# A change to a kernel

A Trainium2 kernel in Tile for eight cores. Each change is traced through the code before it is run; then its result is given, and at the end why.

## The inputs

From the reference program:

~~~python
D_MODEL = 1024
BATCH = 1
SEQ = 1024
DEPTH = 2
N_META = 16
BLOCK = 128
META_PAD = BLOCK - N_META
RMS_EPS = 1e-6
NEG_INF = -1e30
LRU_WIDTH = D_MODEL // 2
LRU_HEADS = 8
LRU_BLOCK_W = LRU_WIDTH // LRU_HEADS
CONV_W = 4
LRU_C = 8.0
ATT_HEADS = 8
ATT_KV_HEADS = 2
ATT_HEAD_DIM = 64
WINDOW = 128
ROPE_THETA = 500000.0
ROT_DIM = ATT_HEAD_DIM // 4
Q_WIDTH = ATT_HEADS * ATT_HEAD_DIM
KV_WIDTH = ATT_KV_HEADS * ATT_HEAD_DIM
AB_IN_WIDTH = 2 * LRU_WIDTH + Q_WIDTH + 2 * KV_WIDTH
AB_OUT_WIDTH = LRU_WIDTH + Q_WIDTH
SPLIT_AB = (LRU_WIDTH, 2 * LRU_WIDTH, 2 * LRU_WIDTH + Q_WIDTH, 2 * LRU_WIDTH + Q_WIDTH + KV_WIDTH)
RET_HEADS = 4
RET_QK_DIM = D_MODEL // RET_HEADS
RET_V_DIM = 2 * D_MODEL // RET_HEADS
RET_THETA = 10000.0
RET_IN_WIDTH = 6 * D_MODEL
SPLIT_RET = (D_MODEL, 2 * D_MODEL, 4 * D_MODEL)
D_FF = -(-8 * D_MODEL // (3 * 256)) * 256
kernel_name = 'hybrid_rglru_swa_retention_block'
F32 = jnp.float32
~~~

The reference program's inputs, by name, type and shape, before any split over the cores:

~~~text
x: bfloat16 [1, 1024, 1024]
meta_tokens: bfloat16 [16, 1024]
mix_norm_ab: bfloat16 [1, 1024]
ab_w_in: bfloat16 [1, 1024, 1792]
lru_conv_w: bfloat16 [1, 4, 512]
lru_conv_b: bfloat16 [1, 512]
lru_w_a: bfloat16 [1, 8, 64, 64]
lru_b_a: bfloat16 [1, 8, 64]
lru_w_i: bfloat16 [1, 8, 64, 64]
lru_b_i: bfloat16 [1, 8, 64]
lru_lambda: bfloat16 [1, 512]
q_norm: bfloat16 [1, 64]
k_norm: bfloat16 [1, 64]
attn_sinks: bfloat16 [1, 8]
ab_w_out: bfloat16 [1, 1024, 1024]
mix_norm_ret: bfloat16 [1, 1024]
ret_w_in: bfloat16 [1, 1024, 6144]
ret_w_out: bfloat16 [1, 2048, 1024]
ffn_norm: bfloat16 [2, 1024]
ffn_w_gu: bfloat16 [2, 1024, 5632]
ffn_w_down: bfloat16 [2, 2816, 1024]
~~~

## The kernel

This version passes the check below. Parts that the changes do not touch are left out, as marked.

~~~python
from contextlib import ExitStack
import numpy as np
import ml_dtypes
import concourse.bass as bass
import concourse.tile as tile
from concourse import mybir
from concourse.kernels.custom_comms.mesh import (
    tile_mesh_allgather_device,
    tile_mesh_alltoall_device,
)
BF = mybir.dt.bfloat16
F32 = mybir.dt.float32
ACT = mybir.ActivationFunctionType
ALU = mybir.AluOpType
AX = mybir.AxisListType
GROUPS = [list(range(8))]
EPS = 1e-6
T = 1040
OWN = 130
NPBF = ml_dtypes.bfloat16
def input_shard_spec():
    return {}
def _tables():
# ... lines 24 to 27 left out
    for b in range(9):
        rows = np.arange(16) if b == 0 else np.arange(128)
        p = rows if b == 0 else 16 + 128 * (b - 1) + rows
        c, s = np.cos(ang[p]), np.sin(ang[p])
        att[rows, b, 0] = np.concatenate([c, c], -1)
        att[rows, b, 1] = np.concatenate([-s, s], -1)
    f_ret = 10000.0 ** (-np.arange(128) / 128.0)
    ang = f_ret[:, None] * np.concatenate([pos[16:], pos[:16]])[None, :]
    tp = np.concatenate([pos[16:], pos[:16]]) - 520.0
    c, s = np.cos(ang), np.sin(ang)
    ret = np.zeros((4, 128, 2, 2, T), np.float64)
    for h in range(4):
        lg = np.log1p(-(2.0 ** (-5.0 - h)))
        dq = np.exp(lg * tp)
        dk = np.exp(-lg * tp) / 16.0
        ret[h, :, 0, 0], ret[h, :, 0, 1] = c * dq, s * dq
        ret[h, :, 1, 0], ret[h, :, 1, 1] = c * dk, s * dk
    j = np.arange(128)
    cst = np.zeros((128, 512), np.float32)
    cst[:, 0:128] = np.eye(128)
    cst[:, 128:256] = np.where(j[None, :] > j[:, None], 0.0, -1e30)
    cst[:, 256:384] = np.where(j[None, :] <= j[:, None], 0.0, -1e30)
    cst[:, 384:512] = j[:, None] <= j[None, :]
    return att, ret.astype(NPBF), cst.astype(NPBF)
def kernel(tc, ins, outs):
    nc = tc.nc
    att_np, ret_np, cst_np = _tables()
    att_d = nc.inline_tensor(att_np, name="att_tab")
    ret_d = nc.inline_tensor(ret_np, name="ret_tab")
    cst_d = nc.inline_tensor(cst_np, name="cst_tab")
    pid = nc.sync.partition_id()
    pg = nc.gpsimd.partition_id()
    pa = nc.scalar.partition_id()
    es = ExitStack()
    with es:
        _body(tc, nc, ins, outs, att_d, ret_d, cst_d, pid, pg, pa, es)
def _body(tc, nc, ins, outs, att_d, ret_d, cst_d, pid, pg, pa, es):
    es.enter_context(nc.allow_non_contiguous_dma(reason="small parameter loads"))
    cp = es.enter_context(tc.sbuf_pool(name="const", bufs=1))
    wp = es.enter_context(tc.sbuf_pool(name="wring", bufs=1))
    ap = es.enter_context(tc.sbuf_pool(name="act", bufs=1))
    ph0 = ExitStack()
    p0 = ph0.enter_context(tc.sbuf_pool(name="ph0", bufs=1, side="right"))
    pp0 = ph0.enter_context(tc.psum_pool(name="psph0", bufs=1))
    x = ins["x"]
    mt = ins["meta_tokens"]
    wi = ins["ab_w_in"]
    cst = cp.tile([128, 512], BF, name="cst")
    nc.sync.dma_start(cst[:], cst_d[:, :])
    ident, mask, caus = cst[:, 0:128], cst[:, 128:384], cst[:, 384:512]
    wab = p0.tile([128, 8, 320], BF, name="wab")
    kv = pa // 4
    def pload(name, src):
        t = cp.tile([128, 8], BF, name=name + "_b")
        nc.scalar.dma_start(t[:], src.rearrange("(k p) -> p k", p=128))
        return t
    def pconv(name, t):
        f = cp.tile([128, 8], F32, name=name)
        nc.vector.tensor_copy(f[:], t[:])
        return f
    g_ab_b = pload("g_ab", ins["mix_norm_ab"][0, :])
    xm = p0.tile([19, 1024], BF, name="xm")
    nc.sync.dma_start(xm[0:16], mt[:, :])
    nc.sync.dma_start(xm[16:19], x[0, 509:512, :])
    ORDER = (1, 5, 2, 6, 3, 7, 4, 8)
    x_sb = {}
    for b in ORDER:
        x_sb[b] = p0.tile([128, 1024], BF, name="x_sb", tag="x_sb", bufs=4)
    def load_x(b):
        nc.sync.dma_start(x_sb[b][:], x[0, (b - 1) * 128:b * 128, :])
    for (o, off) in ((128, pa * 64 + 1024), (192, kv * 64 + 1536), (256, kv * 64 + 1664),
# ... lines 99 to 103 left out
    qkg_b = cp.tile([128, 128], BF, name="qkg_b")
    nc.sync.dma_start(qkg_b[:, 0:64], ins["q_norm"][0, :].partition_broadcast(128))
    nc.sync.dma_start(qkg_b[:, 64:128], ins["k_norm"][0, :].partition_broadcast(128))
    att_t = p0.tile([128, 9, 2, 16], F32, name="att_t")
    nc.sync.dma_start(att_t[:], att_d[:, :, :, :])
    vec_b = cp.tile([128, 9], BF, name="vec_b")
    wbd = cp.tile([128, 2, 128], BF, name="wbd")
# ... lines 111 to 121 left out
    for b in ORDER[2:]:
        load_x(b)
    g_f0_b = pload("g_f0", ins["ffn_norm"][0, :])
    g_rt_b = pload("g_rt", ins["mix_norm_ret"][0, :])
    g_f1_b = pload("g_f1", ins["ffn_norm"][1, :])
    xo = p0.tile([128, 1024], BF, name="xo")
    nc.sync.dma_start(xo[:], x[0, bass.ds(pid * 128, 128), :])
    xom = p0.tile([2, 1024], BF, name="xom")
    nc.sync.dma_start(xom[:], mt[bass.ds(pid * 2, 2), :])
    def wchunk():
        return wp.tile([128, 4096], BF, name="wchunk", tag="w8", bufs=13)
    ab_out = []
    wo = ins["ab_w_out"]
    for c in range(2):
        t = wchunk()
        v = t[:].rearrange("p (r n) -> p r n", r=4)
        nc.sync.dma_start(v[0:64], wo[0, c * 256:(c + 1) * 256, :].rearrange("(r p) n -> p r n", p=64))
        nc.sync.dma_start(v[64:128], wo[0, 512 + c * 256:512 + (c + 1) * 256, :].rearrange("(r p) n -> p r n", p=64))
        ab_out.append(v)
    def load_ffn(l):
        gu, dn = [], []
        src = ins["ffn_w_gu"][l].rearrange("(k p) n -> p k n", p=128)
        for c in range(11):
            t = wchunk()
            v = t[:].rearrange("p (k n) -> p k n", k=8)
            nc.sync.dma_start(v[:, :, 0:256], src[:, :, c * 256:(c + 1) * 256])
            nc.sync.dma_start(v[:, :, 256:512], src[:, :, 2816 + c * 256:2816 + (c + 1) * 256])
            gu.append(v)
        src = ins["ffn_w_down"][l].rearrange("(k p) n -> p k n", p=128)
        for c in range(6):
            t = wchunk()
            n = 4 if c < 5 else 2
            v = t[:].rearrange("p (k n) -> p k n", k=4)
            for i in range(0, n, 2):
                nc.sync.dma_start(v[:, i:i + 2], src[:, c * 4 + i:c * 4 + i + 2, :])
            dn.append(v)
        return gu, dn
    gu0, dn0 = load_ffn(0)
    rw = ins["ret_w_in"][0].rearrange("(k p) n -> p k n", p=128)
    hd = pid // 2
    rot = cp.tile([128, 2, 2, T], BF, name="rot")
    nc.sync.dma_start(rot[:], ret_d[bass.ds(hd, 1), :, :, :, :].rearrange("o p a b t -> p (o a) b t"))
    wqk = wchunk()[:].rearrange("p (k n) -> p k n", k=8)
    nc.sync.dma_start(wqk[:, :, 0:256], rw[:, :, bass.ds(hd * 256, 256)])
    nc.sync.dma_start(wqk[:, :, 256:512], rw[:, :, bass.ds(hd * 256 + 1024, 256)])
    wv = wchunk()[:].rearrange("p (k n) -> p k n", k=8)
    nc.sync.dma_start(wv[:, :, 0:256], rw[:, :, bass.ds(pid * 256 + 2048, 256)])
    wg = []
    for c in range(4):
        v = wchunk()[:].rearrange("p (k n) -> p k n", k=8)
        for i in range(2):
            nc.sync.dma_start(v[:, 4 * i:4 * i + 4], rw[:, 4 * i:4 * i + 4, 4096 + c * 512:4096 + (c + 1) * 512])
        wg.append(v)
    wro = []
    rsrc = ins["ret_w_out"][0].rearrange("(k p) n -> p k n", p=128)
    for c in range(4):
        v = wchunk()[:].rearrange("p (k n) -> p k n", k=4)
        for i in range(0, 4, 2):
            nc.sync.dma_start(v[:, i:i + 2], rsrc[:, c * 4 + i:c * 4 + i + 2, :])
        wro.append(v)
    gu1, dn1 = load_ffn(1)
    g_ab = pconv("g_ab", g_ab_b)
    W = p0.tile([128, 8, 448], BF, name="W")
    for k in range(8):
        nc.vector.tensor_scalar(W[:, k, 128:320], wab[:, k, 128:320], g_ab[:, k:k + 1], None, ALU.mult)
    for k in range(8):
        nc.vector.scalar_tensor_tensor(W[:, k, 320:448], wab[:, k, 128:256], g_ab[:, k:k + 1], W[:, k, 128:256], ALU.mult, ALU.subtract)
    for k in range(8):
        nc.gpsimd.tensor_scalar(W[:, k, 0:128], wab[:, k, 0:128], g_ab[:, k:k + 1], None, ALU.mult)
    qkg = cp.tile([128, 128], F32, name="qkg")
    nc.vector.tensor_copy(qkg[:], qkg_b[:])
    idf = cp.tile([128, 128], F32, name="idf")
    nc.vector.tensor_copy(idf[:], ident)
    ones = cp.tile([128, 128], BF, name="ones")
    nc.vector.memset(ones[:], 1.0)
    mhalf = cp.tile([128, 8], F32, name="mhalf")
    nc.vector.memset(mhalf[:], -0.5)
    eps_t = cp.tile([128, 1], F32, name="eps_t")
    nc.vector.memset(eps_t[:], EPS)
    vec = cp.tile([128, 9], F32, name="vec")
    hb = cp.tile([128, 2], F32, name="hb")
    nsink = cp.tile([128, 1], F32, name="nsink")
    sp = cp.tile([128, 8], F32, name="sp")
    ch = cp.tile([128, 2], F32, name="ch")
    dg = cp.tile([128, 4, 128], BF, name="dg")
    def params():
        nc.vector.tensor_copy(vec[:], vec_b[:])
        nc.vector.tensor_scalar(hb[:], vec[:, 1:3], 0.5, None, ALU.mult)
# ... lines 210 to 226 left out
    NL = 528
    y = ap.tile([128, 8, OWN], BF, name="y")
    hT = ap.tile([128, 8, OWN], F32, name="hT")
    xr = p0.tile([128, 3 + NL], BF, name="xr")
    nc.gpsimd.memset(xr[:, 0:19], 0.0)
    gb = p0.tile([128, NL], F32, name="gb", tag="gbhs")
    v_sb = p0.tile([128, 9, 64], BF, name="v_sb")
    qT = p0.tile([64, T], F32, name="qT")
    kT = p0.tile([64, T], F32, name="kT")
    xT = p0.tile([128, 9, 8, 128], BF, name="xT")
    xc = p0.tile([128, NL], BF, name="xc")
    th_a = p0.tile([128, NL], F32, name="th_a")
    th_i = p0.tile([128, NL], BF, name="th_i")
    a_t = p0.tile([128, NL], F32, name="a_t")
    m_t = p0.tile([128, NL], F32, name="m_t")
    gel = p0.tile([128, NL], BF, name="gel")
    def pst(shape, dt=F32, tag="pt", bufs=2):
        return pp0.tile(shape, dt, name="psb", tag=tag, bufs=bufs)
    def project(blocks, P):
        nb = len(blocks)
        b0 = blocks[0][0]
        qk = p0.tile([128, 2, 2, 64], F32, name="qk", tag="qk", bufs=2)
        st = p0.tile([128, 2, 2], F32, name="st", tag="st%d" % b0)
        for bi, (b, src) in enumerate(blocks):
            junk = p0.tile([128, 1024], BF, name="junk", tag="junk", bufs=1)
# ... lines 252 to 265 left out
        Q = P if b0 else 16
        n2 = nb * 2
        qf = qk[0:Q, 0:nb].rearrange("p b a d -> p (b a) d")
        sq = p0.tile([128, 4, 64], F32, name="sq", tag="sq", bufs=2)
        qr = p0.tile([128, 4], F32, name="qr", tag="qr", bufs=2)
# ... lines 271 to 276 left out
        r2 = p0.tile([128, 2, 2, 16], F32, name="r2", tag="r2", bufs=2)
        qv = qk[0:Q, 0:nb]
        bstep = 1 if nb == 1 else blocks[1][0] - b0
        def tab(i, lo, hi):
            t = att_t[0:Q, b0:b0 + (nb - 1) * bstep + 1:bstep, i, lo:hi]
            return t.unsqueeze(2).to_broadcast([Q, nb, 2, hi - lo])
# ... lines 283 to 299 left out
        for bi, (b, src) in enumerate(blocks):
# ... lines 301 to 303 left out
        rb = p0.tile([128, 2, 128], F32, name="rb", tag="rb", bufs=2)
# ... lines 305 to 315 left out
    def scores(blocks):
        nb = len(blocks)
        meta = blocks[0] == 0
        P = 16 if meta else 128
        asm = p0.tile([128, 5, 2], F32, name="asm", tag="asm", bufs=3)
        p_t = p0.tile([128, 2, 272], BF, name="p_t", tag="p_t", bufs=2)
        S, Ws = [], []
        for i, b in enumerate(blocks):
# ... lines 324 to 326 left out
            if meta:
                W_ = 16
                nc.tensor.matmul(sps[0:16, 0:16], ident[0:16, 0:16], mask[0:16, 128:144], start=True, stop=False, skip_group_check=True)
                nc.tensor.matmul(sps[0:16, 0:16], qT[:, 0:16], kT[:, 0:16], start=False, stop=True, skip_group_check=True)
            else:
                m0 = 128 if b == 1 else 0
                k0 = q0 if b == 1 else q0 - 128
                W_ = 16 + 256 - m0
# ... lines 335 to 342 left out
        A = asm[0:P, :, 0:nb]
# ... lines 344 to 349 left out
    def values(state):
        blocks, Ws, p_t = state
        nb = len(blocks)
        meta = blocks[0] == 0
        P = 16 if meta else 128
        pT = p0.tile([128, 2, 2, 128], BF, name="pT", tag="pT", bufs=2)
        pTm = p0.tile([16, 2, 128], BF, name="pTm", tag="pTm", bufs=2)
# ... lines 357 to 380 left out
    def lru(c0, c1):
        n = c1 - c0
        pt = pst([128, 512])
# ... lines 384 to 396 left out
        w0 = p0.tile([128, 272], F32, name="w0", tag="w0", bufs=1)
        for (p_, d0) in (((0, 64), c0), ((64, 128), max(c0, 16))):
# ... lines 399 to 405 left out
            nc.gpsimd.tensor_tensor(gel[sl, d0:c1], u_, g_, ALU.mult)
    def xblk(b):
        return (b, x_sb[b][:])
    project([(0, xm[:, :])], 19)
    params()
    project([xblk(1), xblk(5)], 128)
    s0 = scores([0])
# ... lines 413 to 428 left out
    hs = p0.tile([128, NL], F32, name="hs", tag="gbhs")
# ... lines 430 to 432 left out
    h0e = p0.tile([128, 1], F32, name="h0e")
# ... lines 434 to 446 left out
    for k in range(8):
        nc.tensor.transpose(tp[:, k, 0:2], xom[:, k * 128:(k + 1) * 128], ident[0:2, 0:2])
    nc.vector.tensor_copy(hT[:, :, 128:130], tp[:, :, 0:2])
    yall = ap.tile([128, 8, OWN], BF, name="yall")
    tile_mesh_alltoall_device(tc, yall[:], y[:], replica_groups=GROUPS)
    ph0.close()
    p1 = es.enter_context(tc.sbuf_pool(name="ph1", bufs=1, side="right", reuse_waits="tile"))
    pp = es.enter_context(tc.psum_pool(name="psph1", bufs=1))
    def ps(shape, dt=F32, tag="ps", bufs=7):
        return pp.tile(shape, dt, name="psb", tag=tag, bufs=bufs)
    g_f0, g_rt, g_f1 = pconv("g_f0", g_f0_b), pconv("g_rt", g_rt_b), pconv("g_f1", g_f1_b)
    sqt = p1.tile([128, 8, OWN], BF, name="sqt")
    def residual(d, pt, n, scale, gain, hg):
        if scale is not None:
            tmp = p1.tile([128, OWN], F32, name="rtmp", tag="rtmp", bufs=2)
            nc.vector.tensor_tensor(tmp[:, 0:n], pt, scale[:, 0:n], ALU.mult)
            nc.vector.tensor_tensor(hT[:, d, 0:n], hT[:, d, 0:n], tmp[:, 0:n], ALU.add)
        else:
            nc.vector.tensor_tensor(hT[:, d, 0:n], hT[:, d, 0:n], pt, ALU.add)
        nc.scalar.mul(hg[:, d, 0:n], hT[:, d, 0:n], gain[:, d:d + 1])
        nc.scalar.activation(sqt[:, d, 0:n], hT[:, d, 0:n], ACT.Square)
    def rstd(n, name):
        pt = ps([128, 512])
        for k in range(8):
            nc.tensor.matmul(pt[:, 0:n], ones[:], sqt[:, k, 0:n], start=(k == 0), stop=(k == 7))
        rs = p1.tile([128, OWN], F32, name=name)
        nc.scalar.activation(rs[:, 0:n], pt[:, 0:n], ACT.Sqrt, scale=1.0 / 1024, bias=eps_t[:])
        nc.vector.reciprocal(rs[:, 0:n], rs[:, 0:n])
        return rs
    def hidden(hg, rsf, gu, n):
        hid = p1.tile([128, 22, OWN], BF, name="hid", tag="hid", bufs=1)
        rs = None
        for c in range(11):
            pgt, put = ps([128, 2, 256]), ps([128, 2, 256])
            for (dst, o) in ((pgt, 0), (put, 256)):
                for i in range(2):
                    for k in range(8):
                        nc.tensor.matmul(dst[:, i, 0:n], gu[c][:, k, o + i * 128:o + (i + 1) * 128], hg[:, k, 0:n], start=(k == 0), stop=(k == 7))
            if rs is None:
                rs = rsf()
            gs = p1.tile([128, 2, OWN], F32, name="gs", tag="gsr", bufs=2)
            nc.vector.tensor_tensor(gs[:, :, 0:n], pgt[:, :, 0:n], rs[:, 0:n].unsqueeze(1).to_broadcast([128, 2, n]), ALU.mult)
            sg = p1.tile([128, 2, OWN], BF, name="sg", tag="sg", bufs=2)
            nc.scalar.activation(sg[:, :, 0:n], gs[:, :, 0:n], ACT.Silu)
            nc.vector.tensor_tensor(hid[:, 2 * c:2 * c + 2, 0:n], sg[:, :, 0:n], put[:, :, 0:n], ALU.mult)
        return hid, rs
    hg0 = p1.tile([128, 8, OWN], BF, name="hg0", tag="hg0")
    for d in range(8):
        pt = ps([128, 512])
        for r in range(8):
            nc.tensor.matmul(pt[:, 0:OWN], ab_out[r // 4][:, r % 4, d * 128:(d + 1) * 128], yall[:, r, :], start=(r == 0), stop=(r == 7))
        residual(d, pt[:, 0:OWN], OWN, None, g_f0, hg0)
    hid, rs0 = hidden(hg0, lambda: rstd(OWN, "rs0"), gu0, OWN)
    hgr = p1.tile([128, 8, OWN], BF, name="hgr")
    hall = [p1.tile([128, 8, 2, OWN], BF, name="hall%d" % i, tag="big%d" % i) for i in range(4)]
    for d in range(8):
        pt = ps([128, 512])
        for k in range(22):
            nc.tensor.matmul(pt[:, 0:OWN], dn0[k // 4][:, k % 4, d * 128:(d + 1) * 128], hid[:, k, :], start=(k == 0), stop=(k == 21))
        residual(d, pt[:, 0:OWN], OWN, rs0, g_rt, hgr)
        if d % 2 == 1:
            tile_mesh_allgather_device(tc, hall[d // 2][:].rearrange("p r k t -> p r (k t)"),
                                       hgr[:, d - 1:d + 1, :].rearrange("p k t -> p (k t)"),
                                       "R p f -> S p R f", replica_groups=GROUPS)
    rsr = rstd(OWN, "rsr")
    rall = p1.tile([128, 8, OWN], F32, name="rall", tag="tA")
    tile_mesh_allgather_device(tc, rall[:], rsr[:], "R p f -> S p R f", replica_groups=GROUPS)
    hm = p1.tile([128, 8, 16], BF, name="hm")
    for i in range(4):
        nc.vector.tensor_copy(hm[:, 2 * i:2 * i + 2].rearrange("p k (r t) -> p r k t", t=2), hall[i][:, :, :, 128:130])
    sgT = p1.tile([128, 16, 128], BF, name="sgT")
    def gate(c):
        pt = ps([128, 4, 128])
        for i in range(4):
            for k in range(8):
                nc.tensor.matmul(pt[:, i, :], wg[c][:, k, i * 128:(i + 1) * 128], hgr[:, k, 0:128], start=(k == 0), stop=(k == 7))
        gs = p1.tile([128, 4, 128], F32, name="gsr", tag="gsr", bufs=2)
        nc.vector.tensor_tensor(gs[:], pt[:], rsr[:, 0:128].unsqueeze(1).to_broadcast([128, 4, 128]), ALU.mult)
        nc.scalar.activation(sgT[:, c * 4:c * 4 + 4, :], gs[:], ACT.Silu)
    gate(0)
    gate(1)
    rx = rall[:, :, 0:128]
    rm = rall[:, :, 128:130]
    r2x = p1.tile([128, 8, OWN], F32, name="r2x", tag="tB")
    nc.vector.tensor_tensor(r2x[:], rall[:], rall[:], ALU.mult)
    for a in range(2):
        src = rall if a == 0 else r2x
        for i in range(2):
            nc.vector.tensor_tensor(rot[:, a, i, 0:1024].rearrange("p (r t) -> p r t", r=8), rot[:, a, i, 0:1024].rearrange("p (r t) -> p r t", r=8), src[:, :, 0:128], ALU.mult)
            nc.vector.tensor_tensor(rot[:, a, i, 1024:T].rearrange("p (r t) -> p r t", r=8), rot[:, a, i, 1024:T].rearrange("p (r t) -> p r t", r=8), src[:, :, 128:130], ALU.mult)
    qkr = p1.tile([128, 2, 2, T], BF, name="qkr")
    for (s0, ns, d0, n) in ((0, 8, 1024, 16), (0, 4, 0, 512), (4, 4, 512, 512)):
        for a in range(2):
            raw = p1.tile([128, 2, 512], BF, name="raw", tag="raw", bufs=2)
            for hh in range(2):
                pt = ps([128, 512])
                for k in range(8):
                    nc.tensor.matmul(pt[:, 0:n], wqk[:, k, a * 256 + hh * 128:a * 256 + (hh + 1) * 128],
                                     hm[:, k, :] if n == 16 else hall[k // 2][:, s0:s0 + ns, k % 2, 0:128], start=(k == 0), stop=(k == 7))
                nc.scalar.copy(raw[:, hh, 0:n], pt[:, 0:n])
            u = p1.tile([128, 2, 512], BF, name="u", tag="u", bufs=2)
            cs, sn = rot[:, a, 0, d0:d0 + n], rot[:, a, 1, d0:d0 + n]
            q1, q2 = raw[:, 0, 0:n], raw[:, 1, 0:n]
            nc.vector.tensor_tensor(u[:, 0, 0:n], q2, sn, ALU.mult)
            nc.vector.tensor_tensor(u[:, 1, 0:n], q1, sn, ALU.mult)
            nc.vector.tensor_tensor(q1, q1, cs, ALU.mult)
            nc.vector.tensor_tensor(q2, q2, cs, ALU.mult)
            nc.vector.tensor_tensor(qkr[:, a, 0, d0:d0 + n], q1, u[:, 0, 0:n], ALU.subtract)
            nc.vector.tensor_tensor(qkr[:, a, 1, d0:d0 + n], q2, u[:, 1, 0:n], ALU.add)
    vr = p1.tile([128, 9, 256], BF, name="vr", tag="tC")
    kt = p1.tile([128, 9, 2, 128], BF, name="kt", tag="tD")
    for c in range(9):
        P = 16 if c == 0 else 128
        d0 = 1024 if c == 0 else (c - 1) * 128
        pt = ps([128, 512])
        for k in range(8):
            lh = hm[:, k, :] if c == 0 else hall[k // 2][:, c - 1, k % 2, 0:128]
            nc.tensor.matmul(pt[0:P, 0:256], lh, wv[:, k, 0:256], start=(k == 0), stop=(k == 7))
        nc.scalar.copy(vr[0:P, c, :], pt[0:P, 0:256])
        tk = ps([128, 2, 128], BF)
        for hh in range(2):
            nc.tensor.transpose(tk[0:P, hh, :], qkr[:, 1, hh, d0:d0 + P], ident)
        nc.scalar.copy(kt[0:P, c], tk[0:P])
    ot = p1.tile([128, 8, 2, 128], BF, name="ot", tag="tB")
    stp = pp.tile([128, 2, 256], F32, name="stp", tag="st", bufs=1)
    for c in range(9):
        P = 16 if c == 0 else 128
        d0 = 1024 if c == 0 else (c - 1) * 128
        if c > 0:
            stb = p1.tile([128, 2, 256], BF, name="stb", tag="stb", bufs=2)
            nc.scalar.copy(stb[:], stp[:])
            sp_ = ps([128, 512])
            for hh in range(2):
                nc.tensor.matmul(sp_[:, 0:128], qkr[:, 1, hh, d0:d0 + 128], qkr[:, 0, hh, d0:d0 + 128], start=(hh == 0), stop=(hh == 1))
            sT = p1.tile([128, 128], BF, name="sT", tag="sT", bufs=2)
# ... lines 582 to 592 left out
    oall = p1.tile([128, 8, 2, 128], BF, name="oall", tag="tA")
# ... lines 594 to 596 left out
    so = p1.tile([128, 16, 128], BF, name="so", tag="tC")
    og = p1.tile([128, 16, 128], BF, name="og", tag="tD")
# ... lines 599 to 601 left out
    pt = ps([128, 4, 128])
# ... lines 603 to 605 left out
    rh = p1.tile([128, 4, 128], F32, name="rh")
    nc.scalar.activation(rh[:], pt[:], ACT.Sqrt, scale=1.0 / 512, bias=eps_t[:])
    nc.vector.reciprocal(rh[:], rh[:])
    rb = p1.tile([128, 4, 128], BF, name="rb")
    nc.vector.tensor_copy(rb[:], rh[:])
    for h in range(4):
        nc.vector.tensor_tensor(og[:, 4 * h:4 * h + 4, :], og[:, 4 * h:4 * h + 4, :], rb[:, h, :].unsqueeze(1).to_broadcast([128, 4, 128]), ALU.mult)
    hg1 = p1.tile([128, 8, OWN], BF, name="hg1", tag="hg0")
    for d in range(8):
        pt = ps([128, 512])
        for k in range(16):
            nc.tensor.matmul(pt[:, 0:128], wro[k // 4][:, k % 4, d * 128:(d + 1) * 128], og[:, k, :], start=(k == 0), stop=(k == 15))
        residual(d, pt[:, 0:128], 128, None, g_f1, hg1)
    hid, rs1 = hidden(hg1, lambda: rstd(128, "rs1"), gu1, 128)
    rtok = p1.tile([128, 1], F32, name="rtok")
    pt = ps([128, 512])
    for k in range(8):
        nc.tensor.matmul(pt[:, 0:1], sqt[:, k, 0:128], ones[:, 0:1], start=(k == 0), stop=(k == 7))
    nc.vector.tensor_scalar(rtok[:], pt[:, 0:1], 1.0 / 1024, EPS, ALU.mult, ALU.add)
    nc.gpsimd.tensor_tensor(rtok[:], rtok[:], mhalf[:, 0:1], ALU.pow)
    htok = p1.tile([128, 1024], F32, name="htok", tag="tB")
    for q in range(2):
        pt = ps([128, 512])
        for i in range(4):
            nc.tensor.transpose(pt[:, i * 128:(i + 1) * 128], hT[:, q * 4 + i, 0:128], idf[:])
        nc.scalar.copy(htok[:, q * 512:(q + 1) * 512], pt[:])
    res = p1.tile([128, 1024], BF, name="res")
    NQ = 4
    w = 1024 // NQ
    for q in range(NQ):
        pt = ps([128, 512])
        for k in range(22):
            nc.tensor.matmul(pt[:, 0:w], hid[:, k, 0:128], dn1[k // 4][:, k % 4, q * w:(q + 1) * w], start=(k == 0), stop=(k == 21))
        nc.vector.scalar_tensor_tensor(res[:, q * w:(q + 1) * w], pt[:, 0:w], rtok[:], htok[:, q * w:(q + 1) * w], ALU.mult, ALU.add)
        ro = p1.tile([128, 8, w], BF, name="ro%d" % q, tag="big%d" % q)
        tile_mesh_allgather_device(tc, ro[:], res[:, q * w:(q + 1) * w], "R p f -> S p R f", replica_groups=GROUPS)
        nc.sync.dma_start(outs[0][0, :, q * w:(q + 1) * w].rearrange("(r p) n -> p r n", p=128), ro[:])
~~~

## The check

Each version is built for the chip and then run in the instruction-level simulator with its race detector on. The run must end, and the outputs must be finite and agree with the reference within bounds. A version can fail by a data race, a semaphore race, a deadlock, NaN or inf, wrong values, a read of memory that it has not written, or a refusal by the build. The simulator fills memory that was never written with NaN and refuses most reads of bytes that still belong to an earlier tile. Tile gives a tile its slot at its first write; tiles of one tag take their slots in the order in which the code first writes them, while other ready work may be reordered; a deadlock over slots is found when the kernel is built.

## Change 1, to the kernel above

~~~diff
--- before.py
+++ after.py
@@ -7,6 +7,13 @@
 from concourse.kernels.custom_comms.mesh import (
     tile_mesh_allgather_device,
     tile_mesh_alltoall_device,
+)
+from concourse.kernels.custom_comms.operand import DstId, remote_transfer
+from concourse.libnrt import (
+    TRN2_NUM_CORES_PER_NODE as NODE,
+    PhysicalAddress,
+    get_dma_mask_from_physical,
+    logical_to_physical_core_id,
 )
 BF = mybir.dt.bfloat16
 F32 = mybir.dt.float32
@@ -35,13 +42,13 @@
     ang = f_ret[:, None] * np.concatenate([pos[16:], pos[:16]])[None, :]
     tp = np.concatenate([pos[16:], pos[:16]]) - 520.0
     c, s = np.cos(ang), np.sin(ang)
-    ret = np.zeros((4, 128, 2, 2, T), np.float64)
+    ret = np.zeros((8, 128, 2, T), np.float64)
     for h in range(4):
         lg = np.log1p(-(2.0 ** (-5.0 - h)))
         dq = np.exp(lg * tp)
         dk = np.exp(-lg * tp) / 16.0
-        ret[h, :, 0, 0], ret[h, :, 0, 1] = c * dq, s * dq
-        ret[h, :, 1, 0], ret[h, :, 1, 1] = c * dk, s * dk
+        ret[2 * h, :, 0], ret[2 * h, :, 1] = c * dq, s * dq
+        ret[2 * h + 1, :, 0], ret[2 * h + 1, :, 1] = c * dk, s * dk
     j = np.arange(128)
     cst = np.zeros((128, 512), np.float32)
     cst[:, 0:128] = np.eye(128)
@@ -61,6 +68,37 @@
     es = ExitStack()
     with es:
         _body(tc, nc, ins, outs, att_d, ret_d, cst_d, pid, pg, pa, es)
+def _peers(n_sends, logical, phys_of, ranks):
+    me = phys_of[logical]
+    out, taken, per = [], 0, 16 // n_sends
+    for r in ranks:
+        dst = phys_of[logical - logical % 8 + r]
+        free = get_dma_mask_from_physical(me, dst) & ~taken
+        mask = sum(1 << e for e in [e for e in range(16) if free >> e & 1][:per])
+        assert bin(mask).count("1") == per
+        taken |= mask
+        out.append((dst, mask))
+    return out
+def _pair_send(tc, out, in_, slots=None):
+    table = {}
+    for parity in (0, 1):
+        phys_of = [logical_to_physical_core_id(l, parity, trn_type="TRN2") for l in range(NODE)]
+        for l in range(NODE):
+            ranks = [(l % 8) ^ 1] + ([l % 8] if slots else [])
+            table[parity, phys_of[l]] = (l % 2, _peers(len(ranks), l, phys_of, ranks))
+    alike = all(table[0, p] == table[1, p] for p in range(NODE))
+    n_eng = 16
+    with tc.collective(replica_groups=GROUPS, shared_outs=[out], sems=1) as cc:
+        for arm in tc.SwitchCoreId([mybir.EngineType.Pool], n=NODE if alike else 4 * NODE):
+            par, sends = table[arm.node_id_4 & 1, arm.pa.phys]
+            dst = slots(par) if slots else out
+            transfers = []
+            for phys, mask in sends:
+                pa = PhysicalAddress.from_phys(phys)
+                transfers.append(remote_transfer(dst_ids=[DstId(rid=pa.rid, pnc=pa.pnc)], dma_engine_mask=mask,
+                                                 remote_sem=cc.sems[0].sem, src=in_, dst=dst))
+            cc.remote_dma_fused(transfers)
+        cc.wait_inc(cc.sems[0], 8 * 2 if slots else n_eng, acquire=[out])
 def _body(tc, nc, ins, outs, att_d, ret_d, cst_d, pid, pg, pa, es):
     es.enter_context(nc.allow_non_contiguous_dma(reason="small parameter loads"))
     cp = es.enter_context(tc.sbuf_pool(name="const", bufs=1))
@@ -128,58 +166,80 @@
     nc.sync.dma_start(xo[:], x[0, bass.ds(pid * 128, 128), :])
     xom = p0.tile([2, 1024], BF, name="xom")
     nc.sync.dma_start(xom[:], mt[bass.ds(pid * 2, 2), :])
-    def wchunk():
-        return wp.tile([128, 4096], BF, name="wchunk", tag="w8", bufs=13)
-    ab_out = []
+    f = pid % 2
+    hd = pid // 2
+    RING = 13
+    loads = []
+    def chunk(fill):
+        box = []
+        def go():
+            t = wp.tile([128, 4096], BF, name="wchunk", tag="w8", bufs=RING)
+            box.append(fill(t))
+        loads.append(go)
+        return box
+    def pump(n=1):
+        for _ in range(n):
+            if loads:
+                loads.pop(0)()
     wo = ins["ab_w_out"]
-    for c in range(2):
-        t = wchunk()
-        v = t[:].rearrange("p (r n) -> p r n", r=4)
-        nc.sync.dma_start(v[0:64], wo[0, c * 256:(c + 1) * 256, :].rearrange("(r p) n -> p r n", p=64))
-        nc.sync.dma_start(v[64:128], wo[0, 512 + c * 256:512 + (c + 1) * 256, :].rearrange("(r p) n -> p r n", p=64))
-        ab_out.append(v)
-    def load_ffn(l):
-        gu, dn = [], []
-        src = ins["ffn_w_gu"][l].rearrange("(k p) n -> p k n", p=128)
-        for c in range(11):
-            t = wchunk()
-            v = t[:].rearrange("p (k n) -> p k n", k=8)
-            nc.sync.dma_start(v[:, :, 0:256], src[:, :, c * 256:(c + 1) * 256])
-            nc.sync.dma_start(v[:, :, 256:512], src[:, :, 2816 + c * 256:2816 + (c + 1) * 256])
-            gu.append(v)
-        src = ins["ffn_w_down"][l].rearrange("(k p) n -> p k n", p=128)
-        for c in range(6):
-            t = wchunk()
-            n = 4 if c < 5 else 2
+    def f_out(c):
+        def fill(t):
+            v = t[:].rearrange("p (r n) -> p r n", r=4)
+            nc.sync.dma_start(v[0:64], wo[0, c * 256:(c + 1) * 256, :].rearrange("(r p) n -> p r n", p=64))
+            nc.sync.dma_start(v[64:128], wo[0, 512 + c * 256:512 + (c + 1) * 256, :].rearrange("(r p) n -> p r n", p=64))
+            return v
+        return fill
+    def f_gu(l, c):
+        def fill(t):
+            n = 256 if c < 5 else 128
+            v = t[:, 0:16 * n].rearrange("p (k n) -> p k n", k=8)
+            src = ins["ffn_w_gu"][l].rearrange("(k p) n -> p k n", p=128)
+            for i in range(2):
+                nc.sync.dma_start(v[:, :, i * n:(i + 1) * n], src[:, :, bass.ds(f * 1408 + (i * 2816 + c * 256), n)])
+            return v
+        return fill
+    def f_dn(l, c):
+        def fill(t):
+            n = 4 if c < 2 else 3
             v = t[:].rearrange("p (k n) -> p k n", k=4)
             for i in range(0, n, 2):
-                nc.sync.dma_start(v[:, i:i + 2], src[:, c * 4 + i:c * 4 + i + 2, :])
-            dn.append(v)
-        return gu, dn
-    gu0, dn0 = load_ffn(0)
+                m = min(2, n - i)
+                nc.sync.dma_start(v[:, i:i + m], ins["ffn_w_down"][l, bass.ds(f * 1408 + (c * 4 + i) * 128, m * 128), :].rearrange("(k p) n -> p k n", p=128))
+            return v
+        return fill
     rw = ins["ret_w_in"][0].rearrange("(k p) n -> p k n", p=128)
-    hd = pid // 2
-    rot = cp.tile([128, 2, 2, T], BF, name="rot")
-    nc.sync.dma_start(rot[:], ret_d[bass.ds(hd, 1), :, :, :, :].rearrange("o p a b t -> p (o a) b t"))
-    wqk = wchunk()[:].rearrange("p (k n) -> p k n", k=8)
-    nc.sync.dma_start(wqk[:, :, 0:256], rw[:, :, bass.ds(hd * 256, 256)])
-    nc.sync.dma_start(wqk[:, :, 256:512], rw[:, :, bass.ds(hd * 256 + 1024, 256)])
-    wv = wchunk()[:].rearrange("p (k n) -> p k n", k=8)
-    nc.sync.dma_start(wv[:, :, 0:256], rw[:, :, bass.ds(pid * 256 + 2048, 256)])
-    wg = []
-    for c in range(4):
-        v = wchunk()[:].rearrange("p (k n) -> p k n", k=8)
-        for i in range(2):
-            nc.sync.dma_start(v[:, 4 * i:4 * i + 4], rw[:, 4 * i:4 * i + 4, 4096 + c * 512:4096 + (c + 1) * 512])
-        wg.append(v)
-    wro = []
+    def f_qkv(t):
+        v = t[:].rearrange("p (k n) -> p k n", k=8)
+        nc.sync.dma_start(v[:, :, 0:256], rw[:, :, bass.ds(hd * 256 + f * 1024, 256)])
+        nc.sync.dma_start(v[:, :, 256:512], rw[:, :, bass.ds(pid * 256 + 2048, 256)])
+        return v
+    def f_g(c):
+        def fill(t):
+            v = t[:].rearrange("p (k n) -> p k n", k=8)
+            for i in range(2):
+                nc.sync.dma_start(v[:, 4 * i:4 * i + 4], rw[:, 4 * i:4 * i + 4, 4096 + c * 512:4096 + (c + 1) * 512])
+            return v
+        return fill
     rsrc = ins["ret_w_out"][0].rearrange("(k p) n -> p k n", p=128)
-    for c in range(4):
-        v = wchunk()[:].rearrange("p (k n) -> p k n", k=4)
-        for i in range(0, 4, 2):
-            nc.sync.dma_start(v[:, i:i + 2], rsrc[:, c * 4 + i:c * 4 + i + 2, :])
-        wro.append(v)
-    gu1, dn1 = load_ffn(1)
+    def f_ro(c):
+        def fill(t):
+            v = t[:].rearrange("p (k n) -> p k n", k=4)
+            for i in range(0, 4, 2):
+                nc.sync.dma_start(v[:, i:i + 2], rsrc[:, c * 4 + i:c * 4 + i + 2, :])
+            return v
+        return fill
+    ab_out = [chunk(f_out(c)) for c in range(2)]
+    gu0 = [chunk(f_gu(0, c)) for c in range(6)]
+    dn0 = [chunk(f_dn(0, c)) for c in range(3)]
+    wg01 = [chunk(f_g(c)) for c in range(2)]
+    wqkv = chunk(f_qkv)
+    wg = wg01 + [chunk(f_g(c)) for c in range(2, 4)]
+    wro = [chunk(f_ro(c)) for c in range(4)]
+    gu1 = [chunk(f_gu(1, c)) for c in range(6)]
+    dn1 = [chunk(f_dn(1, c)) for c in range(3)]
+    rot = cp.tile([128, 2, T], BF, name="rot")
+    pump(RING)
+    nc.sync.dma_start(rot[:], ret_d[bass.ds(pid, 1), :, :, :].rearrange("o p b t -> p (o b) t"))
     g_ab = pconv("g_ab", g_ab_b)
     W = p0.tile([128, 8, 448], BF, name="W")
     for k in range(8):
@@ -473,36 +533,64 @@
         nc.scalar.activation(rs[:, 0:n], pt[:, 0:n], ACT.Sqrt, scale=1.0 / 1024, bias=eps_t[:])
         nc.vector.reciprocal(rs[:, 0:n], rs[:, 0:n])
         return rs
-    def hidden(hg, rsf, gu, n):
-        hid = p1.tile([128, 22, OWN], BF, name="hid", tag="hid", bufs=1)
+    def swiglu_up(hg, hn, rsf, send, gu, n):
+        hid = p1.tile([128, 2, 11, OWN], BF, name="hid", tag="hid", bufs=1)
         rs = None
-        for c in range(11):
-            pgt, put = ps([128, 2, 256]), ps([128, 2, 256])
-            for (dst, o) in ((pgt, 0), (put, 256)):
-                for i in range(2):
-                    for k in range(8):
-                        nc.tensor.matmul(dst[:, i, 0:n], gu[c][:, k, o + i * 128:o + (i + 1) * 128], hg[:, k, 0:n], start=(k == 0), stop=(k == 7))
-            if rs is None:
-                rs = rsf()
-            gs = p1.tile([128, 2, OWN], F32, name="gs", tag="gsr", bufs=2)
-            nc.vector.tensor_tensor(gs[:, :, 0:n], pgt[:, :, 0:n], rs[:, 0:n].unsqueeze(1).to_broadcast([128, 2, n]), ALU.mult)
-            sg = p1.tile([128, 2, OWN], BF, name="sg", tag="sg", bufs=2)
-            nc.scalar.activation(sg[:, :, 0:n], gs[:, :, 0:n], ACT.Silu)
-            nc.vector.tensor_tensor(hid[:, 2 * c:2 * c + 2, 0:n], sg[:, :, 0:n], put[:, :, 0:n], ALU.mult)
+        for s in range(2):
+            src = hg if s == 0 else hn
+            for c in range(6):
+                nb = 2 if c < 5 else 1
+                w = gu[c][0]
+                pgt, put = ps([128, 2, 256]), ps([128, 2, 256])
+                for (dst, o) in ((pgt, 0), (put, nb * 128)):
+                    for i in range(nb):
+                        for k in range(8):
+                            nc.tensor.matmul(dst[:, i, 0:n], w[:, k, o + i * 128:o + (i + 1) * 128], src[:, k, 0:n], start=(k == 0), stop=(k == 7))
+                if rs is None:
+                    rs = rsf()
+                    send(rs)
+                sg = p1.tile([128, 2, OWN], BF, name="sg", tag="sg", bufs=2)
+                if s == 0:
+                    gs = p1.tile([128, 2, OWN], F32, name="gs", tag="gsr", bufs=2)
+                    nc.vector.tensor_tensor(gs[:, 0:nb, 0:n], pgt[:, 0:nb, 0:n], rs[:, 0:n].unsqueeze(1).to_broadcast([128, nb, n]), ALU.mult)
+                    nc.scalar.activation(sg[:, 0:nb, 0:n], gs[:, 0:nb, 0:n], ACT.Silu)
+                else:
+                    nc.scalar.activation(sg[:, 0:nb, 0:n], pgt[:, 0:nb, 0:n], ACT.Silu)
+                    pump()
+                nc.vector.tensor_tensor(hid[:, s, 2 * c:2 * c + nb, 0:n], sg[:, 0:nb, 0:n], put[:, 0:nb, 0:n], ALU.mult)
         return hid, rs
+    def sender(gain, hnr, n):
+        def send(rs):
+            hns = p1.tile([128, 8, OWN], BF, name="hns", tag="hns")
+            for d in range(8):
+                nc.vector.scalar_tensor_tensor(hns[:, d, 0:n], hT[:, d, 0:n], gain[:, d:d + 1], rs[:, 0:n], ALU.mult, ALU.mult)
+            _pair_send(tc, hnr[:], hns[:])
+        return send
     hg0 = p1.tile([128, 8, OWN], BF, name="hg0", tag="hg0")
     for d in range(8):
         pt = ps([128, 512])
         for r in range(8):
-            nc.tensor.matmul(pt[:, 0:OWN], ab_out[r // 4][:, r % 4, d * 128:(d + 1) * 128], yall[:, r, :], start=(r == 0), stop=(r == 7))
+            nc.tensor.matmul(pt[:, 0:OWN], ab_out[r // 4][0][:, r % 4, d * 128:(d + 1) * 128], yall[:, r, :], start=(r == 0), stop=(r == 7))
         residual(d, pt[:, 0:OWN], OWN, None, g_f0, hg0)
-    hid, rs0 = hidden(hg0, lambda: rstd(OWN, "rs0"), gu0, OWN)
+    pump(2)
+    hnr = p1.tile([128, 8, OWN], BF, name="hnr", tag="hnr")
+    hid, rs0 = swiglu_up(hg0, hnr, lambda: rstd(OWN, "rs0"), sender(g_f0, hnr, OWN), gu0, OWN)
+    snd = p1.tile([128, 8, OWN], F32, name="snd", tag="snd")
+    rcv = p1.tile([128, 8, OWN], F32, name="rcv", tag="tC")
+    for d in range(8):
+        pt = ps([128, 512])
+        for k in range(11):
+            nc.tensor.matmul(pt[:, 0:OWN], dn0[k // 4][0][:, k % 4, d * 128:(d + 1) * 128], hid[:, 1, k, :], start=(k == 0), stop=(k == 10))
+        nc.scalar.copy(snd[:, d, :], pt[:, 0:OWN])
+        if d % 4 == 3:
+            _pair_send(tc, rcv[:, d - 3:d + 1, :], snd[:, d - 3:d + 1, :])
     hgr = p1.tile([128, 8, OWN], BF, name="hgr")
     hall = [p1.tile([128, 8, 2, OWN], BF, name="hall%d" % i, tag="big%d" % i) for i in range(4)]
     for d in range(8):
         pt = ps([128, 512])
-        for k in range(22):
-            nc.tensor.matmul(pt[:, 0:OWN], dn0[k // 4][:, k % 4, d * 128:(d + 1) * 128], hid[:, k, :], start=(k == 0), stop=(k == 21))
+        for k in range(11):
+            nc.tensor.matmul(pt[:, 0:OWN], dn0[k // 4][0][:, k % 4, d * 128:(d + 1) * 128], hid[:, 0, k, :], start=(k == 0), stop=(k == 10))
+        nc.vector.tensor_tensor(hT[:, d, :], hT[:, d, :], rcv[:, d, :], ALU.add)
         residual(d, pt[:, 0:OWN], OWN, rs0, g_rt, hgr)
         if d % 2 == 1:
             tile_mesh_allgather_device(tc, hall[d // 2][:].rearrange("p r k t -> p r (k t)"),
@@ -511,6 +599,7 @@
     rsr = rstd(OWN, "rsr")
     rall = p1.tile([128, 8, OWN], F32, name="rall", tag="tA")
     tile_mesh_allgather_device(tc, rall[:], rsr[:], "R p f -> S p R f", replica_groups=GROUPS)
+    pump(3)
     hm = p1.tile([128, 8, 16], BF, name="hm")
     for i in range(4):
         nc.vector.tensor_copy(hm[:, 2 * i:2 * i + 2].rearrange("p k (r t) -> p r k t", t=2), hall[i][:, :, :, 128:130])
@@ -519,54 +608,64 @@
         pt = ps([128, 4, 128])
         for i in range(4):
             for k in range(8):
-                nc.tensor.matmul(pt[:, i, :], wg[c][:, k, i * 128:(i + 1) * 128], hgr[:, k, 0:128], start=(k == 0), stop=(k == 7))
+                nc.tensor.matmul(pt[:, i, :], wg[c][0][:, k, i * 128:(i + 1) * 128], hgr[:, k, 0:128], start=(k == 0), stop=(k == 7))
         gs = p1.tile([128, 4, 128], F32, name="gsr", tag="gsr", bufs=2)
         nc.vector.tensor_tensor(gs[:], pt[:], rsr[:, 0:128].unsqueeze(1).to_broadcast([128, 4, 128]), ALU.mult)
         nc.scalar.activation(sgT[:, c * 4:c * 4 + 4, :], gs[:], ACT.Silu)
+        pump()
     gate(0)
     gate(1)
-    rx = rall[:, :, 0:128]
-    rm = rall[:, :, 128:130]
-    r2x = p1.tile([128, 8, OWN], F32, name="r2x", tag="tB")
-    nc.vector.tensor_tensor(r2x[:], rall[:], rall[:], ALU.mult)
-    for a in range(2):
-        src = rall if a == 0 else r2x
-        for i in range(2):
-            nc.vector.tensor_tensor(rot[:, a, i, 0:1024].rearrange("p (r t) -> p r t", r=8), rot[:, a, i, 0:1024].rearrange("p (r t) -> p r t", r=8), src[:, :, 0:128], ALU.mult)
-            nc.vector.tensor_tensor(rot[:, a, i, 1024:T].rearrange("p (r t) -> p r t", r=8), rot[:, a, i, 1024:T].rearrange("p (r t) -> p r t", r=8), src[:, :, 128:130], ALU.mult)
+    rm = p1.tile([128, 16], F32, name="rm")
+    nc.vector.tensor_copy(rm[:].rearrange("p (r t) -> p r t", t=2), rall[:, :, 128:130])
+    for i in range(2):
+        nc.vector.tensor_tensor(rot[:, i, 0:1024].rearrange("p (r t) -> p r t", r=8), rot[:, i, 0:1024].rearrange("p (r t) -> p r t", r=8), rall[:, :, 0:128], ALU.mult)
+        nc.vector.tensor_tensor(rot[:, i, 1024:T], rot[:, i, 1024:T], rm[:], ALU.mult)
+    prt = ps([128, 512])
+    nc.tensor.matmul(prt[0:16, 0:1], rm[0:1, :], idf[0:1, 0:1], start=True, stop=True)
+    for s in range(8):
+        nc.tensor.matmul(prt[:, 1 + s:2 + s], rall[0:1, s, 0:128], idf[0:1, 0:1], start=True, stop=True)
+    rt = p1.tile([128, 9], F32, name="rt")
+    nc.vector.tensor_copy(rt[:, 1:9], prt[:, 1:9])
+    nc.vector.tensor_copy(rt[0:16, 0:1], prt[0:16, 0:1])
+    qkm = p1.tile([128, 2, T], BF, name="qkm", tag="snd")
     qkr = p1.tile([128, 2, 2, T], BF, name="qkr")
+    wqk = wqkv[0]
     for (s0, ns, d0, n) in ((0, 8, 1024, 16), (0, 4, 0, 512), (4, 4, 512, 512)):
-        for a in range(2):
-            raw = p1.tile([128, 2, 512], BF, name="raw", tag="raw", bufs=2)
-            for hh in range(2):
-                pt = ps([128, 512])
-                for k in range(8):
-                    nc.tensor.matmul(pt[:, 0:n], wqk[:, k, a * 256 + hh * 128:a * 256 + (hh + 1) * 128],
-                                     hm[:, k, :] if n == 16 else hall[k // 2][:, s0:s0 + ns, k % 2, 0:128], start=(k == 0), stop=(k == 7))
-                nc.scalar.copy(raw[:, hh, 0:n], pt[:, 0:n])
-            u = p1.tile([128, 2, 512], BF, name="u", tag="u", bufs=2)
-            cs, sn = rot[:, a, 0, d0:d0 + n], rot[:, a, 1, d0:d0 + n]
-            q1, q2 = raw[:, 0, 0:n], raw[:, 1, 0:n]
-            nc.vector.tensor_tensor(u[:, 0, 0:n], q2, sn, ALU.mult)
-            nc.vector.tensor_tensor(u[:, 1, 0:n], q1, sn, ALU.mult)
-            nc.vector.tensor_tensor(q1, q1, cs, ALU.mult)
-            nc.vector.tensor_tensor(q2, q2, cs, ALU.mult)
-            nc.vector.tensor_tensor(qkr[:, a, 0, d0:d0 + n], q1, u[:, 0, 0:n], ALU.subtract)
-            nc.vector.tensor_tensor(qkr[:, a, 1, d0:d0 + n], q2, u[:, 1, 0:n], ALU.add)
+        raw = p1.tile([128, 2, 512], BF, name="raw", tag="raw", bufs=2)
+        for hh in range(2):
+            pt = ps([128, 512])
+            for k in range(8):
+                nc.tensor.matmul(pt[:, 0:n], wqk[:, k, hh * 128:(hh + 1) * 128],
+                                 hm[:, k, :] if n == 16 else hall[k // 2][:, s0:s0 + ns, k % 2, 0:128], start=(k == 0), stop=(k == 7))
+            nc.scalar.copy(raw[:, hh, 0:n], pt[:, 0:n])
+        u = p1.tile([128, 2, 512], BF, name="u", tag="u", bufs=1)
+        cs, sn = rot[:, 0, d0:d0 + n], rot[:, 1, d0:d0 + n]
+        q1, q2 = raw[:, 0, 0:n], raw[:, 1, 0:n]
+        nc.vector.tensor_tensor(u[:, 0, 0:n], q2, sn, ALU.mult)
+        nc.vector.tensor_tensor(u[:, 1, 0:n], q1, sn, ALU.mult)
+        nc.vector.tensor_tensor(q1, q1, cs, ALU.mult)
+        nc.vector.tensor_tensor(q2, q2, cs, ALU.mult)
+        nc.vector.tensor_tensor(qkm[:, 0, d0:d0 + n], q1, u[:, 0, 0:n], ALU.subtract)
+        nc.vector.tensor_tensor(qkm[:, 1, d0:d0 + n], q2, u[:, 1, 0:n], ALU.add)
+    _pair_send(tc, qkr[:].rearrange("p a b t -> p (a b t)"), qkm[:].rearrange("p b t -> p (b t)"),
+               slots=lambda par: qkr[:, par].rearrange("p b t -> p (b t)"))
     vr = p1.tile([128, 9, 256], BF, name="vr", tag="tC")
-    kt = p1.tile([128, 9, 2, 128], BF, name="kt", tag="tD")
     for c in range(9):
         P = 16 if c == 0 else 128
-        d0 = 1024 if c == 0 else (c - 1) * 128
         pt = ps([128, 512])
         for k in range(8):
             lh = hm[:, k, :] if c == 0 else hall[k // 2][:, c - 1, k % 2, 0:128]
-            nc.tensor.matmul(pt[0:P, 0:256], lh, wv[:, k, 0:256], start=(k == 0), stop=(k == 7))
-        nc.scalar.copy(vr[0:P, c, :], pt[0:P, 0:256])
+            nc.tensor.matmul(pt[0:P, 0:256], lh, wqk[:, k, 256:512], start=(k == 0), stop=(k == 7))
+        nc.scalar.mul(vr[0:P, c, :], pt[0:P, 0:256], rt[0:P, c:c + 1])
+    pump()
+    kt = p1.tile([128, 9, 2, 128], BF, name="kt", tag="tD")
+    for c in range(8):
+        P = 16 if c == 0 else 128
+        d0 = 1024 if c == 0 else (c - 1) * 128
         tk = ps([128, 2, 128], BF)
         for hh in range(2):
             nc.tensor.transpose(tk[0:P, hh, :], qkr[:, 1, hh, d0:d0 + P], ident)
-        nc.scalar.copy(kt[0:P, c], tk[0:P])
+        nc.vector.tensor_copy(kt[0:P, c], tk[0:P])
     ot = p1.tile([128, 8, 2, 128], BF, name="ot", tag="tB")
     stp = pp.tile([128, 2, 256], F32, name="stp", tag="st", bufs=1)
     for c in range(9):
@@ -614,9 +713,11 @@
     for d in range(8):
         pt = ps([128, 512])
         for k in range(16):
-            nc.tensor.matmul(pt[:, 0:128], wro[k // 4][:, k % 4, d * 128:(d + 1) * 128], og[:, k, :], start=(k == 0), stop=(k == 15))
+            nc.tensor.matmul(pt[:, 0:128], wro[k // 4][0][:, k % 4, d * 128:(d + 1) * 128], og[:, k, :], start=(k == 0), stop=(k == 15))
         residual(d, pt[:, 0:128], 128, None, g_f1, hg1)
-    hid, rs1 = hidden(hg1, lambda: rstd(128, "rs1"), gu1, 128)
+    pump(4)
+    hnr = p1.tile([128, 8, OWN], BF, name="hnr", tag="hnr")
+    hid, rs1 = swiglu_up(hg1, hnr, lambda: rstd(128, "rs1"), sender(g_f1, hnr, 128), gu1, 128)
     rtok = p1.tile([128, 1], F32, name="rtok")
     pt = ps([128, 512])
     for k in range(8):
@@ -629,13 +730,22 @@
         for i in range(4):
             nc.tensor.transpose(pt[:, i * 128:(i + 1) * 128], hT[:, q * 4 + i, 0:128], idf[:])
         nc.scalar.copy(htok[:, q * 512:(q + 1) * 512], pt[:])
+    snd = p1.tile([128, 1024], F32, name="snd1", tag="snd")
+    rcv = p1.tile([128, 1024], F32, name="rcv1", tag="tC")
+    for q in range(2):
+        pt = ps([128, 512])
+        for k in range(11):
+            nc.tensor.matmul(pt[:], hid[:, 1, k, 0:128], dn1[k // 4][0][:, k % 4, q * 512:(q + 1) * 512], start=(k == 0), stop=(k == 10))
+        nc.scalar.copy(snd[:, q * 512:(q + 1) * 512], pt[:])
+        _pair_send(tc, rcv[:, q * 512:(q + 1) * 512], snd[:, q * 512:(q + 1) * 512])
     res = p1.tile([128, 1024], BF, name="res")
     NQ = 4
     w = 1024 // NQ
     for q in range(NQ):
         pt = ps([128, 512])
-        for k in range(22):
-            nc.tensor.matmul(pt[:, 0:w], hid[:, k, 0:128], dn1[k // 4][:, k % 4, q * w:(q + 1) * w], start=(k == 0), stop=(k == 21))
+        for k in range(11):
+            nc.tensor.matmul(pt[:, 0:w], hid[:, 0, k, 0:128], dn1[k // 4][0][:, k % 4, q * w:(q + 1) * w], start=(k == 0), stop=(k == 10))
+        nc.vector.tensor_tensor(htok[:, q * w:(q + 1) * w], htok[:, q * w:(q + 1) * w], rcv[:, q * w:(q + 1) * w], ALU.add)
         nc.vector.scalar_tensor_tensor(res[:, q * w:(q + 1) * w], pt[:, 0:w], rtok[:], htok[:, q * w:(q + 1) * w], ALU.mult, ALU.add)
         ro = p1.tile([128, 8, w], BF, name="ro%d" % q, tag="big%d" % q)
         tile_mesh_allgather_device(tc, ro[:], res[:, q * w:(q + 1) * w], "R p f -> S p R f", replica_groups=GROUPS)
~~~

### Trace

**Step 1. The diff, hunk by hunk.**
- Imports: remote-transfer helpers.
- `_tables`: `ret` becomes (8, 128, 2, T), with row 2h for q and row 2h+1 for k.
- `_peers`, `_pair_send`: pair exchange, one semaphore, target 16.
- Loads: deferred through `chunk`/`pump` on ring `w8` (13 slots); FFN weights halve by `f`; `wqkv` merges two chunks; `rot` halves.
- `swiglu_up`, `sender`: `hid` [128,2,11,OWN]; new tiles `hns`, `hnr`.
- Layer 0 down projection: `snd`, and `rcv` in tag `tC`.
- Retention: `rm`, `prt`, `rt`, `qkm` (tag `snd`), exchange into `qkr`; v is scaled by `rt`; the `kt` loop runs `range(8)`; `r2x` is gone.
- Layer 1: second `hnr`, second `swiglu_up`, `snd1`, `rcv1`.

**Step 2. Tables.** For `pid` = 2h+f, `ret_d[bass.ds(pid, 1)]` gives q tables at f=0 and k tables at f=1. `f_qkv` loads column `hd * 256 + f * 1024`, also q at f=0 and k at f=1. The two agree.

**Step 3. Semaphore counts.** Without slots, one peer sends over `per = 16 // 1` engines, and the wait is `n_eng` = 16. With slots, each core sends to its peer and to itself on 8 engines each, so each receives 8+8, and the wait is `8 * 2`. The `taken` mask keeps the two sends on separate engines. `slots(par)` uses the sender's parity, so the even core fills `qkr[:, 0]` and the odd core `qkr[:, 1]`. Both halves are covered. Whether the routing masks contain enough engines rests on a helper that is not printed, and the assert would stop the build if not. Readiness of a peer's output is declared by `shared_outs=[out]`; its internals are not printed.

**Step 4. Weight ring.** The first 13 loads are `ab_out` 2, `gu0` 6, `dn0` 3, `wg` 2. Sixteen remain: `wqkv`, `wg` 2, `wro` 4, `gu1` 6, `dn1` 3. `pump(2)` follows the `ab_out` matmuls and loads `wqkv` and `wg[2]`. Six pumps at s=1 each follow that `gu[c]`'s last matmuls: `wg[3]`, four `wro`, `gu1[0]`. `pump(3)` after `dn0` loads `gu1[1..3]`. Gates 0 and 1 load `gu1[4]` and `gu1[5]`; the pump after v, the last reader of `wqk`, loads `dn1[0]`. Two are left; the other gate calls are in omitted lines, and `pump(4)` would load them anyway before layer 1. No load is written ahead of the reader that frees its slot.

**Step 5. FFN shapes.** `c < 5` gives 256 columns and c=5 gives 128: 5·256+128 = 1408. Up weights start at `n`, matching `nb * 128`. `f_dn` takes 4, 4, 3 row blocks, total 11; k=10 reads chunk 2, index 2, written by the i=2 trip with m=1. Closed.

**Step 6. Arithmetic.** At s=0 only the gate is scaled by `rs`; the up factor is scaled later by `rs0` or `rtok`. At s=1 the input `hn` is already normalized, so `rcv` is added unscaled. Both layers agree. K tables now carry one factor of `rall`, and v carries the other through `rt`. `rstd` sums with `ones`, so every partition holds the same value, and row 0 suffices for `rt`.

**Step 7. `prt` in PSUM.** Nine one-column matmuls, each `start=True, stop=True`, share a bank. The Trainium skill says `first_mm` clears bits over the bank but not data, and nothing accumulates here. `rt` copies columns 1:9 in full and column 0 only for rows 0:16, all written. `vr` at c=0 uses 16 rows. Operands are fp32 SBUF, output is PSUM; legal.

**Step 8. Space.** Padded to 32 bytes. Const, visible tiles: 8800. Ring: 13·8192 = 106496. Act: 8320. In ph1: `sqt` 2080, `rtmp` 1088, three rstd tiles 1632, `hid` 5728, `gsr` 4096, `sg` 1088, `hg0`+`hgr` 4160, `hall` 16640, `tA` 4160, `hm` 256, `sgT` 4096, `tB` 4096, `rm`+`rt` 128, `snd` 4160, `qkr` 8320, `raw` 4096, `u` 2048, `tC`+`tD` 9216, `stb`+`sT` 2560, `rh`+`rb` 3072, `hns`+`hnr` 4160, `rtok` 32, `res` 2048: 88960. Total 212576 against about 208 KiB. It fits by a few hundred bytes if omitted lines add no tile. This stays a modest risk.

**Step 9. `kt[:, 8]`.** The loop is now c = 0..7, so block 8 (tokens 896 to 1023) is never written. Does anyone read it? The state after c=8 has no later consumer, since `stb` copies `stp` at the start of each trip. The state update itself is in the omitted lines; a guard there cannot be checked.

**Step 10. `hns` and the sent range.** `sender` writes `hns[:, d, 0:n]` for d = 0..7, then calls `_pair_send(tc, hnr[:], hns[:])`.

Layer 0: n = OWN = 130. Columns 0..129 are all written, and the send reads 130. Fine.

Layer 1: `sender(g_f1, hnr, 128)`. A new `hns` tile is made, tag `hns`, one slot. Only columns 0..127 of each d are written. The send still takes `hns[:]`, so in each of eight rows per partition it reads columns 128 and 129, 16 elements in all. Does anything else write them? `send` is the only place naming `hns`, and its one compute statement stops at `n`. Those bytes hold the layer 0 tile's values.

So the remote DMA reads bytes that still belong to an earlier tile, on every core and every schedule. The receiver uses only `src[:, k, 0:n]`, so values would be unharmed; the read itself is the fault.

**Step 11. Remaining places.** `hid` at layer 1 is read as `0:128` only. `snd`, `qkm` and `snd1` are filled before being sent: `qkm` by segments 0:512, 512:1024 and 1024:1040. `rcv` (`tC`) precedes `vr`, `so` and `rcv1` in first-write order. `scalar_tensor_tensor` in `sender` has SBUF inputs all at partition 0, so no quadrant mismatch arises.

**Step 12. Weighing.** The layer 1 send of `hns[:]` is certain from printed lines and does not depend on ordering. The `kt` tail would be met earlier, but only if unseen lines read it, and would be a similar fault. Space is close but appears to fit. The forecast is a refused read of an earlier tile's bytes at the second `hns` send; the main doubt is whether the ownership check covers the remote transfer's source.

Verdict before the run: it reads memory that it has not written, or goes out of bounds (chance of passing: 20 in 100).

### Result

The version failed with a semaphore race.

~~~text
concourse.bass_interp.WorkerRaceCondition: Worker process crashed during simulation: 4 (exit code 1), 6 (exit code 1)
Worker 4 raised bass_rust.SemaphoreRace: core 6 (I-1865) increments semaphore 255:monotonic_255 from 32 to 34 and is ordered neither after Pool (I-1281)'s wait for it >= 32 nor after core 5 (I-1271) (incremented it to 18), core 0 (I-1271) (incremented it to 20), core 3 (I-1271) (incremented it to 22), core 2 (I-1271) (incremented it to 24), core 6 (I-1271) (incremented it to 26), core 4 (I-1271) (incremented it to 28), core 1 (I-1271) (incremented it to 30), core 7 (I-1271) (incremented it to 32), which that wait counted: on hardware it may land first and be what that wait saw instead.
(The other workers' errors are in this exception's `raised`, and on stderr.)
~~~

## Why change 1 failed

Another version passed the same check. Against the failing version (the hunks that bear on the fault; 5 others are left out):

~~~diff
--- before.py
+++ after.py
@@ -88,7 +88,7 @@
             table[parity, phys_of[l]] = (l % 2, _peers(len(ranks), l, phys_of, ranks))
     alike = all(table[0, p] == table[1, p] for p in range(NODE))
     n_eng = 16
-    with tc.collective(replica_groups=GROUPS, shared_outs=[out], sems=1) as cc:
+    with tc.collective(replica_groups=GROUPS, shared_outs=[out], sems=1, alternate_barrier_sems=True) as cc:
         for arm in tc.SwitchCoreId([mybir.EngineType.Pool], n=NODE if alike else 4 * NODE):
             par, sends = table[arm.node_id_4 & 1, arm.pa.phys]
             dst = slots(par) if slots else out
@@ -515,6 +515,10 @@
     def ps(shape, dt=F32, tag="ps", bufs=7):
         return pp.tile(shape, dt, name="psb", tag=tag, bufs=bufs)
     g_f0, g_rt, g_f1 = pconv("g_f0", g_f0_b), pconv("g_rt", g_rt_b), pconv("g_f1", g_f1_b)
+    hns = p1.tile([128, 8, OWN], BF, name="hns")
+    hnr = p1.tile([128, 8, OWN], BF, name="hnr")
+    snd = p1.tile([128, 8, OWN], F32, name="snd")
+    rcv = p1.tile([128, 8, OWN], F32, name="rcv")
     sqt = p1.tile([128, 8, OWN], BF, name="sqt")
     def residual(d, pt, n, scale, gain, hg):
         if scale is not None:
@@ -561,7 +565,6 @@
         return hid, rs
     def sender(gain, hnr, n):
         def send(rs):
-            hns = p1.tile([128, 8, OWN], BF, name="hns", tag="hns")
             for d in range(8):
                 nc.vector.scalar_tensor_tensor(hns[:, d, 0:n], hT[:, d, 0:n], gain[:, d:d + 1], rs[:, 0:n], ALU.mult, ALU.mult)
             _pair_send(tc, hnr[:], hns[:])
~~~

Every `_pair_send` opens `tc.collective(..., shared_outs=[out], sems=1)`, and its entry barrier counts arrivals from all eight cores. The message shows that count on semaphore 255: eight increments of 2 from the instructions I-1271 raise it from 16 to 32, and core 3's Pool I-1281 waits for 32. Core 6's I-1865 then adds 2 to the same semaphore for a later barrier, likely the next `_pair_send`.

Nothing orders that increment after core 3's wait. The exchange joins only `(l % 8) ^ 1`, so after the barrier core 6 hears from core 7, never from core 3; core 3's own barrier signal went out before core 3's wait and says nothing about that wait. `cc.wait_inc` itself holds no engine; it gates later users of `out`. The rule, from the message: an increment ordered neither after the wait nor after the increments it counted might be counted instead of one of them.

As its name says, `alternate_barrier_sems=True` sends the next barrier to another semaphore. By inference, a core returns to the first only after a full count on the second, which includes core 3's signal, sent after core 3's earlier wait. That orders the increment, so it is a cure.

On a chip only the checker objects, likely: core 6 signals again after its own full count, so every core had already arrived and an early pass by core 3 would release nothing too soon.

The trace in hindsight. Step 3 went wrong. It counted only `cc.sems[0]`, 16 and 8+8, and set the barrier aside with "Readiness of a peer's output is declared by `shared_outs=[out]`". It never asked which semaphore successive barriers use, or what holds a fast pair back from the next one. The printed code shows several `_pair_send` calls over `GROUPS`, two of them in the `d % 4 == 3` loop, each joining only `(l % 8) ^ 1`. No step asked what orders one pair against another. The passing kernel had no pair exchange: its collectives were the alltoall and allgather helpers, which exchange data among all eight cores; how they place their barriers is not printed.

Step 10's second fault is sound as reading: the layer 1 `hns` leaves columns 128 and 129 unwritten while `hns[:]` is sent. The failing run stopped at the race and does not report that send, so whether the simulator refuses it was not tested. The passing version lacks it: one `hns` serves both layers, and layer 0 wrote all 130 columns. The error lay in ranking it as the first failure.

To carry over. When a change adds a collective that joins only pairs but opens with a barrier over all cores, check what orders one core's next barrier increment after every other core's wait on the same semaphore, or after the increments which that wait counted. Counting the data semaphore does not answer that.
